# A change to a kernel

A Trainium2 kernel in raw Bass. Each change is traced through the code before it is run; then its result is given, and at the end why.

## The inputs

From the reference program:

~~~python
D_MODEL = 1024
BATCH = 1
SEQ = 512
DEPTH = 2
DEC_BATCH = 8
DEC_SEQ = 1
PAST_LEN = 1024
PAGE_SIZE = 128
N_MIXERS = 2
N_NSA_LAYERS = (DEPTH + 1) // 2
N_SSM_LAYERS = DEPTH // 2
N_HEADS = 16
HEAD_DIM = 64
N_KV_HEADS = 4
GROUP = N_HEADS // N_KV_HEADS
CMP_BLOCK = 32
CMP_STRIDE = 16
CMP_RATIO = CMP_BLOCK // CMP_STRIDE
SEL_BLOCK = 64
TOP_N = 16
WINDOW = 512
Q_CHUNK = 64
ROPE_THETA = 10000.0
Q_W = N_HEADS * HEAD_DIM
KV_W = N_KV_HEADS * HEAD_DIM
IN_W = Q_W + 6 * KV_W + 3 * N_HEADS
SSM_GROUP = 16
SSM_GROUPS = D_MODEL // SSM_GROUP
SSM_STATE = 64
D_FF = 4 * D_MODEL
EPS = 1e-6
NEG = -1e30
FORCE = 1e9
kernel_name = 'nsa_s5_hybrid_decoder_step'
~~~

The reference program's inputs, by name, type and shape:

~~~text
x_prompt: float32 [1, 512, 1024]
x_sample: float32 [8, 1, 1024]
cache_kv_cmp: float32 [1, 80, 128, 2, 4, 64]
cache_kv_sel: float32 [1, 80, 128, 2, 4, 64]
cache_kv_win: float32 [1, 8, 512, 2, 4, 64]
state_ssm: float32 [1, 8, 2, 64, 64]
page_table: int32 [8, 8]
norm_g: float32 [2, 4, 1024]
mlp_w1: float32 [2, 1024, 4096]
mlp_w2: float32 [2, 4096, 1024]
nsa_w_in: float32 [1, 1024, 2608]
nsa_w_o: float32 [1, 1024, 1024]
nsa_cmp_w1: float32 [1, 2, 2048, 64]
nsa_cmp_w2: float32 [1, 2, 64, 64]
nsa_cmp_pe: float32 [1, 2, 32, 64]
s5_a_re: float32 [1, 64, 64]
s5_a_im: float32 [1, 64, 64]
s5_log_dt: float32 [1, 64]
s5_b_re: float32 [1, 64, 64, 16]
s5_b_im: float32 [1, 64, 64, 16]
s5_c_re: float32 [1, 64, 16, 64]
s5_c_im: float32 [1, 64, 16, 64]
s5_d: float32 [1, 1024]
s5_w_glu: float32 [1, 1024, 1024]
s5_b_glu: float32 [1, 1024]
~~~

## The kernel

This version passes the check below. Parts that the changes do not touch are left out, as marked.

~~~python
from contextlib import ExitStack, contextmanager
import numpy as np
import concourse.bass as bass
from concourse import mybir
F32 = mybir.dt.float32
I32 = mybir.dt.int32
ACT = mybir.ActivationFunctionType
ALU = mybir.AluOpType
AX = mybir.AxisListType
P = 128
D = 1024
SEQ = 512
NB = 8
# ... lines 14 to 16 left out
QT = SEQ // P
DFF = 4 * D
KF = DFF // P
NH, HD, NKV, GRP = 16, 64, 4, 4
KVW = NKV * HD
ROW = 2 * KVW
PAST, PAGE = 1024, 128
NPAGE = PAST // PAGE
POOL_PAGES = (5 * NB * NPAGE + 3) // 4
WIN = 512
STRIDE = 16
NSUB = PAST // STRIDE
NCS = NSUB - 1
# ... lines 30 to 36 left out
G, CH, NS = 64, 16, 64
GP = G // 2
L = 8
NCH = SEQ // L
def constants():
# ... lines 42 to 46 left out
    rows = np.zeros((P, QT + 1, 2, half), np.float32)
# ... lines 48 to 77 left out
        self.psum = ctx.enter_context(nc.psum_tensor("psum", [P, 8, 512], F32))
# ... lines 79 to 101 left out
def stage_out_mlp(c, layer, w_mix, x, y, places, first, tables):
    nc, ps = c.nc, c.psum
# ... lines 104 to 177 left out
    with nc.Block() as block:
        @block.sync
        def _(sp):
            stored = 0
            for j in range(1, 2 + GROUPS_U):
# ... lines 183 to 191 left out
                for n in range(2 * j - 4, 2 * j - 2) if j >= 2 else ():
                    b, half = divmod(n, 2)
                    rows = slice(0, WIN // 2) if half == 0 else slice(WIN // 2, WIN - 1)
                    sp.dma_start(win_out[b, rows], win[b, rows.start + 1:rows.stop + 1]).then_inc(win_moved, 16)
# ... lines 196 to 406 left out
        def _(act):
# ... lines 408 to 411 left out
            def keep_mix(n):
# ... lines 413 to 415 left out
                nc.scalar.copy(y[:, n // 8 * 4 + n % 4, cols(n % 8 // 4)], bank).then_inc(mix_kept, 1)
# ... lines 417 to 459 left out
            for q in range(PAIRS):
# ... lines 461 to 464 left out
                nc.scalar.copy(p1_up, ps[:, U1, 0:HALF]).then_inc(up_kept, 1)
                for e in range(4):
# ... lines 467 to 471 left out
                    elif e == 3:
                        tables.all_stored(act)
                        nc.scalar.copy(late_t[1][:], up_t[:, 2]).then_inc(t_moved, 1)
                        nc.scalar.copy(late_t[0][:, KC:2 * KC], up_t[:, 1]).then_inc(t_moved, 1)
                        nc.scalar.copy(late_t[2][:], up_t[:, 3, 0:KC - 1]).then_inc(t_moved, 1)
                        nc.scalar.copy(late_t[3][:], up_t[:, 3, KC - 1:]).then_inc(t_moved, 1)
                        nc.scalar.copy(late_t[0][:, 0:KC], up_t[:, 0]).then_inc(t_moved, 1)
# ... lines 479 to 484 left out
            for r in range(PASSES):
# ... lines 486 to 488 left out
                nc.scalar.copy(p1_down, ps[:, B1, 0:HALF]).then_inc(p1_kept, 1)
# ... lines 490 to 500 left out
        def _(dve):
# ... lines 502 to 612 left out
            for q in range(PAIRS):
                def up_product(dst, bank, kept, n, at):
# ... lines 615 to 617 left out
                    ve.tensor_add(dst, ps[:, bank, 0:HALF], kept).then_inc(up_joined, 1)
# ... lines 619 to 641 left out
            for s in range(STEPS):
                r, chunk = divmod(s, NCHUNK)
                done = 7 * s
                def joined_product(dst, bank, kept, n, at):
# ... lines 646 to 648 left out
                    ve.tensor_add(dst, ps[:, bank, 0:HALF], kept).then_inc(down_joined, 1)
# ... lines 650 to 703 left out
def stage_glu_mlp(c, layer, w_mix, x, y, places, first, bias):
    nc, ps = c.nc, c.psum
# ... lines 706 to 761 left out
    with nc.Block() as block:
# ... lines 763 to 976 left out
        def _(act):
# ... lines 978 to 989 left out
            def keep_last(h, m):
# ... lines 991 to 993 left out
                nc.scalar.copy(y[:, LAST + m, cols(h)], bank).then_inc(last_kept, 1)
# ... lines 995 to 1031 left out
            for q in range(PAIRS):
# ... lines 1033 to 1037 left out
                nc.scalar.copy(p1_up, ps[:, B1, 0:HALF]).then_inc(up_kept, 1)
# ... lines 1039 to 1042 left out
            for r in range(PASSES):
# ... lines 1044 to 1046 left out
                nc.scalar.copy(p1_down, ps[:, B1, 0:HALF]).then_inc(p1_kept, 1)
# ... lines 1048 to 1053 left out
            for n in range(4):
                t, kk = n // 2, n % 2
                act.wait_ge(y_turned, n + 1)
                nc.scalar.copy(yr[:, t, kk * NG:(kk + 1) * NG], ps[:, Y_BANKS[t][kk], :]).then_inc(act_kept, 1)
            keep_last(1, 1)
            root("down", 1)
            for n in (0, 1, 2, 3, 5):
                t, kk = n % 3 + 2, n // 3
                act.wait_ge(y_turned, n + 5)
                nc.scalar.copy(yr[0:rows_of(t), t, kk * NG:(kk + 1) * NG], ps[0:rows_of(t), Y_BANKS[t][kk], :]).then_inc(act_kept, 1)
        @block.vector
        def _(dve):
# ... lines 1066 to 1180 left out
            for q in range(PAIRS):
                def up_product(dst, bank, kept, n, at):
# ... lines 1183 to 1185 left out
                    ve.tensor_add(dst, ps[:, bank, 0:HALF], kept).then_inc(up_joined, 1)
# ... lines 1187 to 1206 left out
            for s in range(STEPS):
                r, chunk = divmod(s, NCHUNK)
                done = 7 * s
                def joined_product(dst, bank, kept, n, at):
# ... lines 1211 to 1213 left out
                    ve.tensor_add(dst, ps[:, bank, 0:HALF], kept).then_inc(down_joined, 1)
# ... lines 1215 to 1248 left out
def stage_project(c):
    nc, ps = c.nc, c.psum
# ... lines 1251 to 1256 left out
    squared, rooted, inverse, diag_made, spread, rs_kept = (c.sem(f"x_{n}") for n in ("squared", "rooted", "inverse", "diag_made", "spread", "rs_kept"))
# ... lines 1258 to 1273 left out
    with ExitStack() as mine:
# ... lines 1275 to 1291 left out
        with nc.Block() as block:
            @block.sync
            def _(sp):
# ... lines 1295 to 1325 left out
                for i, b in enumerate(ORDER_KV):
                    for t in range(QT + 1):
# ... lines 1328 to 1334 left out
                        sp.dma_start(dst, c.kv[0:rows_of(t), t, b, :]).then_inc(written, 16)
                c.kv_written = (written, 16 * nrow)
            @block.tensor
            def _(pe):
# ... lines 1339 to 1354 left out
                def spread_rs():
# ... lines 1356 to 1358 left out
                    nc.tensor.matmul(ps[:, 6, 0:NB], c.ones[0:NB, :], diag[0:NB, QT, 0:NB], start=True, stop=True).then_inc(spread, 1)
# ... lines 1360 to 1448 left out
            def _(act):
# ... lines 1450 to 1463 left out
                act.wait_ge(spread, 1)
                nc.scalar.mul(rs[:, 0:SEQ], ps[:, 7, :], -SCALE * D)
                nc.scalar.mul(rs[:, SEQ:T], ps[:, 6, 0:NB], -SCALE * D).then_inc(rs_kept, 1)
                step = nq
                act.wait_ge(inverse, 4)
                for i, b in enumerate(ORDER_KV):
                    for t in range(QT + 1):
                        n = rows_of(t)
                        if t == 1 and i > 0 or t == 3 and i == 0:
# ... lines 1473 to 1475 left out
                            nc.scalar.copy(parts, ps[:, 7, :]).then_inc(parts_kept, 1)
                        act.wait_ge(filled, step + 1)
                        nc.scalar.mul(c.kv[0:n, t, b, :], ps[0:n, step % 6, :], rs_tok[0:n, 0, t:t + 1]).then_inc(freed, 1)
# ... lines 1479 to 1485 left out
            def _(dve):
# ... lines 1487 to 1506 left out
                for rows, ts in ((slice(0, P), slice(0, QT)), (slice(0, NB), slice(QT, QT + 1))):
                    nc.vector.reciprocal(rs_tok[rows, 0, ts], stat[rows, 1, ts]).then_inc(inverse, 1)
                dve.wait_ge(inverse, 2)
                for rows, ts in ((slice(0, P), slice(0, QT)), (slice(0, NB), slice(QT, QT + 1))):
                    nc.vector.tensor_scalar(rs_tok[rows, 1, ts], rs_tok[rows, 0, ts], -1.0, None, ALU.mult).then_inc(inverse, 1)
# ... lines 1512 to 1577 left out
def compress_first_loads(c, sp):
    for kv in range(2):
        w = c.dram["nsa_cmp_w1"][0, kv].rearrange("(r t d) e -> r d t e", r=2, d=HD)
        for r in range(2):
            for copy in range(2):
                sp.dma_start(c.cmp_w1[copy * HD:(copy + 1) * HD, kv, :, r], w[r]).then_inc(c.cmp_w_ready, 16)
        for d in range(2):
            sp.dma_start(c.cmp_w2[:, kv, d], c.dram["nsa_cmp_w2"][0, kv]).then_inc(c.cmp_w_ready, 16)
# ... lines 1586 to 1588 left out
def stage_compress(c):
    nc, ps = c.nc, c.psum
# ... lines 1591 to 1594 left out
    turned, kept, summed = c.sem("cmp_turned"), [c.sem("cmp_kept_dve"), c.sem("cmp_kept_act")], c.sem("cmp_summed")
# ... lines 1596 to 1600 left out
    with ExitStack() as mine:
# ... lines 1602 to 1610 left out
        def wait_kept(eng, n):
            for e in range(2):
                if (n + 1 - e) // 2 > 0:
                    eng.wait_ge(kept[e], (n + 1 - e) // 2)
        def empty(eng, copy, n):
# ... lines 1616 to 1621 left out
            copy(xt[:, i % 2, :, at:at + w], ps[:, n % 3, :].rearrange("p (x t) -> p t x", t=STRIDE)).then_inc(kept[n % 2], 1)
        with nc.Block() as block:
# ... lines 1624 to 1635 left out
            def _(pe):
# ... lines 1637 to 1639 left out
                def tail(i):
                    kv = i % 2
# ... lines 1642 to 1657 left out
                def turn(n):
                    i, q, hp = turns[n]
                    u, kv = divmod(i, 2)
# ... lines 1661 to 1705 left out
            def _(act):
                def finish(i):
                    kv = i % 2
# ... lines 1709 to 1733 left out
            def _(dve):
# ... lines 1735 to 1739 left out
                def keep_bias(kv):
                    dve.wait_ge(summed, kv + 1)
                    bank = ps[:, 3 + 2 * kv, PE0:PE0 + 2]
                    nc.vector.tensor_copy(bias[HD:P, 0, kv:kv + 1], bank[0:HD, 0:1]).then_inc(bias_done, 1)
                    dve.wait_ge(bias_done, kv + 1)
                    nc.vector.tensor_add(bias[HD:P, 1, kv:kv + 1], bank[HD:P, 1:2], bias[HD:P, 0, kv:kv + 1]).then_inc(bias_kept, 1)
                def copy_out(i):
                    u, kv = divmod(i, 2)
# ... lines 1748 to 1760 left out
                    elif u == 0:
                        nc.vector.tensor_copy(c.vcp[0:nk, :], bank[0:nk, 0:KVW]).then_inc(out_kept, 1)
# ... lines 1763 to 1788 left out
def stage_prompt_attention(c, cache):
    nc, ps = c.nc, c.psum
# ... lines 1791 to 1794 left out
    k_turned, k_kept, spread = c.sem("att_k_turned"), [c.sem("att_k_kept_dve"), c.sem("att_k_kept_act")], c.sem("attc_spread")
    cleared, v_spread = c.sem("attc_cleared"), c.sem("attc_v_spread")
    c_scored, c_masked, c_least, c_subbed, c_exped, c_link, c_weight, c_scaled, c_turned, c_kept = (
        c.sem(f"attc_{x}") for x in ("scored", "masked", "least", "subbed", "exped", "link", "weight", "scaled", "turned", "kept"))
    scored, lowered, exped, recip, weighed = (c.sem(f"att_{x}") for x in ("scored", "lowered", "exped", "recip", "weighed"))
    scaled, turned, kept = ([c.sem(f"att_{x}_{par}") for par in ("even", "odd")] for x in ("scaled", "turned", "kept"))
    o_filled, o_kept = c.sem("att_o_filled"), c.sem("att_o_kept")
    with ExitStack() as mine:
# ... lines 1803 to 1806 left out
        pT = c.buf("att_pT", [P, 2, 2, QT, SEQ], ctx=mine)
# ... lines 1808 to 1813 left out
        pcT = old[:, NKV * SEQ:2 * NKV * SEQ].rearrange("p (h x) -> p h x", h=NKV)
# ... lines 1815 to 1820 left out
        with nc.Block() as block:
            @block.tensor
            def _(pe):
                def scores(n):
# ... lines 1825 to 1827 left out
                    for par in range(2):
                        rows = slice(par * HD, par * HD + HD)
                        mm = nc.tensor.matmul(ps[:, 2 * (n % 2) + par, 0:(i + 1) * P], c.qrT[rows, hp, i * P:(i + 1) * P],
                                              kT[rows, kind, hp // 2, 0:(i + 1) * P], start=True, stop=True)
                    mm.then_inc(scored, 1)
                def turn(n):
                    hp, kind, i = unit(n)
                    for par in range(2):
                        pe.wait_ge(scaled[par], n + 1)
                        if n >= 1:
                            pe.wait_ge(kept[par], n)
                        for j in range(i + 1):
                            mm = nc.tensor.transpose(ps[:, 4 + par, j * P:(j + 1) * P], pr[:, n % PR, par, j * P:(j + 1) * P], c.ident[:])
                        mm.then_inc(turned[par], 1)
                def values(n):
                    hp, kind, i = unit(n)
                    h = hp // 2
                    if kind == 0:
                        if hp >= 2:
                            pe.wait_ge(o_kept, hp - 1)
                        if hp % 2 == 1:
                            pe.wait_ge(c_kept, h + 1)
                    for par in range(2):
                        pe.wait_ge(kept[par], n + 1)
                    for j in range(QT):
                        for par in range(2):
                            mm = nc.tensor.matmul(ps[par * HD:(par + 1) * HD, 6 + hp % 2, j * P:SEQ],
                                                  c.kv[:, j, 1 + kind, KVW + h * HD:KVW + (h + 1) * HD],
                                                  pT[:, kind, par, j, j * P:SEQ], start=(kind == 0 and j == 0), stop=False)
                    if kind == 1:
                        if hp % 2 == 0:
                            pe.wait_ge(c_kept, h + 1)
                        if hp == 0:
                            pe.wait_ge(v_spread, GRP)
                        mm = nc.tensor.matmul(ps[:, 6 + hp % 2, :], vcz[:, h, hp % 2], pcT[:, h, :], start=False, stop=True)
                    mm.then_inc(o_filled, 1)
                def turn_c(h):
                    pe.wait_ge(c_scaled, h + 1)
                    if h >= 1:
                        pe.wait_ge(o_kept, 2 * h)
# ... lines 1868 to 1870 left out
                for n in range(4):
                    kind, a = divmod(n, 2)
                    for t in range(QT):
                        mm = nc.tensor.transpose(ps[:, n, t * P:(t + 1) * P], c.kv[:, t, 1 + kind, a * P:(a + 1) * P], c.ident[:])
# ... lines 1875 to 1882 left out
                pe.wait_ge(spread, 2)
# ... lines 1884 to 1893 left out
                for n in range(2, NU + LAG_PV):
# ... lines 1895 to 1904 left out
                    if n >= LAG_PV and (n - LAG_PV) % QT == QT - 1:
                        values(n - LAG_PV)
            @block.vector
            def _(dve):
                def keep_odd(n):
# ... lines 1910 to 1913 left out
                    nc.vector.tensor_copy(pT[:, kind, 1, 0:i + 1, i * P:(i + 1) * P],
                                          ps[:, 5, 0:(i + 1) * P].rearrange("p (j q) -> p j q", q=P)).then_inc(kept[1], 1)
# ... lines 1916 to 1950 left out
                for n in range(NU + LAG):
                    if n < NU:
# ... lines 1953 to 1955 left out
                        for par in range(2):
                            if n >= PR:
                                dve.wait_ge(turned[par], n - PR + 1)
                            nc.vector.tensor_tensor_reduce(pr[:, n % PR, par, 0:w], ps[:, 2 * (n % 2) + par, 0:w], c.causal[:, SEQ - w:SEQ], 1.0,
                                                           3e38, ALU.add, ALU.min, low[:, n % 4, par:par + 1]).then_inc(lowered, 1)
# ... lines 1961 to 1993 left out
            def _(act):
                def keep_even(n):
# ... lines 1996 to 1999 left out
                    nc.scalar.copy(pT[:, kind, 0, 0:i + 1, i * P:(i + 1) * P],
                                   ps[:, 4, 0:(i + 1) * P].rearrange("p (j q) -> p j q", q=P)).then_inc(kept[0], 1)
                for n in range(4):
                    kind, a = divmod(n, 2)
                    act.wait_ge(k_kept[0], 2 * (n + 1))
                    for to in range(2):
                        nc.scalar.copy(kT[to * HD:(to + 1) * HD, kind, 2 * a + 1, :], ps[HD:P, n, :]).then_inc(k_kept[1], 1)
                act.wait_ge(cleared, 2)
                for g in range(GRP):
                    nc.scalar.copy(vcz[32 * g:32 * g + NCP, :, g // 2, g % 2 * HD:(g % 2 + 1) * HD],
                                   c.vcp[0:NCP, :].rearrange("p (h d) -> p h d", h=NKV)).then_inc(v_spread, 1)
                for n in range(NU + LAG_PV + 1):
                    if LAG <= n < NU + LAG:
                        keep_even(n - LAG)
                    if n < NU:
                        hp, kind, i = unit(n)
                        w = (i + 1) * P
                        for par in range(2):
                            act.wait_ge(lowered, 2 * n + par + 1)
                            nc.scalar.activation(pr[:, n % PR, par, 0:w], pr[:, n % PR, par, 0:w], ACT.Exp, scale=-1.0,
                                                 bias=low[:, n % 4, par:par + 1], accum_out=tot[:, n % 4, par:par + 1]).then_inc(exped, 1)
# ... lines 2021 to 2030 left out
                    if n % (4 * QT) == 2 * QT + 3 and n < NU:
                        h = n // (4 * QT)
                        act.wait_ge(c_turned, h + 1)
                        nc.scalar.copy(pcT[:, h, :], ps[:, 7, :]).then_inc(c_kept, 1)
                    if n >= LAG_PV and (n - LAG_PV) % (2 * QT) == 0 and n > LAG_PV:
                        hp = (n - LAG_PV) // (2 * QT) - 1
                        act.wait_ge(o_filled, 2 * (hp + 1))
                        nc.scalar.copy(c.oT[:, hp, 0:SEQ], ps[:, 6 + hp % 2, :]).then_inc(o_kept, 1)
            @block.gpsimd
            def _(pool):
# ... lines 2041 to 2044 left out
                for w in range(2):
                    rows = slice(w * HD, (w + 1) * HD)
                    ve.tensor_copy(kcz[rows, :, w, 0:NCP], c.kcp[rows]).then_inc(spread, 1)
                cache.read_table(pool, "pool")
            @block.sync
            def _(sp):
                cache.read_table(sp, "sp")
                sp.wait_ge(c.h_stored, 16)
                cache.first_selected(sp)
                sp.wait_ge(k_turned, 4)
                cache.first_windows(sp)
NKC = PAST // P
NWC = WIN // P
NC_S = NKC + NWC
def sample_query_parts(c):
    nc, ps = c.nc, c.psum
    cleared, put, gates_out, k_turned = c.sem("sq_cleared"), c.sem("sq_put"), c.sem("sq_gates"), c.sem("sq_k_turned")
    k_kept = c.sem("sq_k_kept")
    def pool_part(pool):
        for b in range(NB):
            pool.dma_start(c.gates_s[b * NH:(b + 1) * NH, :],
# ... lines 2066 to 2068 left out
        for which, src in enumerate((c.qT, c.qrT)):
            flat = c.qz[:, which].rearrange("p a b x -> p a (b x)")
            for t in range(KD):
                a, kv2 = t // 4, t // 2 % 2
                for par in range(2):
                    h = 2 * t + par
                    base = flat[kv2 * HD:(kv2 + 1) * HD, a, :]
                    dst = bass.AP(base.tensor, base.offset + h, [list(base.ap[0]), [P + NH, NB]])
                    nc.gpsimd.tensor_copy(dst, src[par * HD:(par + 1) * HD, t, SEQ:T]).then_inc(put, 1)
        pool.wait_ge(gates_out, 16 * NB)
    def pe_part(pe):
        for which in range(2):
            for a in range(2):
                mm = nc.tensor.transpose(ps[:, 6, (which * 2 + a) * NB:(which * 2 + a + 1) * NB],
                                         c.kv[0:NB, QT, 1 + which, a * P:(a + 1) * P], c.ident[0:NB, 0:NB])
# ... lines 2084 to 2090 left out
class SampleCache:
    PARTS = (2, 0, 1)
    OWN = {"sp": (0, 1, 4, 5), "pool": (2, 3, 6, 7)}
    def __init__(self, c):
        self.c, self.values = c, {}
# ... lines 2096 to 2099 left out
        self.kept_h = c.hT[:].rearrange("p k t -> p (k t)")[:, 0:16 * KVW].rearrange("p (s x) -> p s x", x=KVW)
        self.more = None
    def dead(self, q):
        row, half = ((0, 0), (0, 1), (1, 0), (2, 0))[q]
        return self.c.kv[:, 0:QT, row, half * KVW:(half + 1) * KVW]
# ... lines 2105 to 2111 left out
    def v_slots(self, b, n):
        region, at = divmod(b * NC_S + 4 * n, 16)
        if region == 0:
            return self.more[:, 64 + at:68 + at] if at < 8 else self.c.kv[:, 0:QT, 1 + (at - 8) // 4, KVW:]
        if region == 1:
            return self.dead(at // 4)
        return self.more[:, 16 * (region - 2) + at:16 * (region - 2) + at + 4]
    def v_free(self, b, n):
        return (0, 8, 24, 32, 40, 48)[(b * NC_S + 4 * n) // 16]
# ... lines 2121 to 2123 left out
    def read_table(self, eng, name):
        for b in self.OWN[name]:
            self.values[b] = [self.table(eng, b, j) for j in range(NPAGE)]
    def page(self, value, kv):
        rows = self.sel_pages[bass.ds(value, 1), :, :].rearrange("g t x -> (g t) x")
        return rows[:, kv * KVW:(kv + 1) * KVW]
    def first_selected(self, sp):
        for q in range(4):
            b, dst = 2 * q, self.k_slots(0, 0, q)
            for i in range(4):
                value = self.values[b][i] if b in self.OWN["sp"] else self.table(sp, b, i)
                sp.dma_start(dst[:, i, :], self.page(value, 0)).then_inc(self.k_landed[0][0][0], 16)
    def window_keys(self, eng, j, q, e):
        eng.dma_start(self.k_slots(j, 2, q), self.win[2 * q + j, :, :, 0:KVW]).then_inc(self.k_landed[j][2][e], 16)
# ... lines 2138 to 2140 left out
    def keys(self, eng, j, part, q):
# ... lines 2142 to 2144 left out
        else:
            for i in range(4):
                eng.dma_start(dst[:, i, :], self.page(self.values[b][part * 4 + i], 0)).then_inc(self.k_landed[j][part][q % 2], 16)
    def rows_values(self, eng, b, turned):
        for n in range(3):
            dst = self.v_slots(b, n)
            if self.v_free(b, n):
                eng.wait_ge(turned, self.v_free(b, n))
            if n == 0:
                eng.dma_start(dst, self.win[b, :, :, KVW:]).then_inc(self.v_landed[b], 16)
            else:
                for i in range(4):
                    eng.dma_start(dst[:, i, :], self.page(self.values[b][4 * n - 4 + i], 1)).then_inc(self.v_landed[b], 16)
def stage_sample_attention(c, cache):
    nc, ps = c.nc, c.psum
    PARTS = cache.PARTS
    KT = 6
    k_landed, v_landed = cache.k_landed, cache.v_landed
    v_read = c.sem("sa_v_read")
    turned, kept, scored, s_done = c.sem("sa_turned"), [c.sem("sa_kept_act"), c.sem("sa_kept_dve")], c.sem("sa_scored"), c.sem("sa_scores_done")
    link = c.sem("sa_link")
    low_ready, exped, weighed = ([c.sem(f"sa_{x}_{w}") for w in ("cmp", "win", "sel")] for x in ("low", "exped", "weighed"))
    imp_in, imp_out, o_done, o_kept, o_rows = (c.sem(f"sa_{x}") for x in ("imp_in", "imp_out", "o_done", "o_kept", "o_rows"))
    p_turned, p_kept = ([c.sem(f"sa_p_{x}_{w}") for w in ("cmp", "win", "sel")] for x in ("turned", "kept"))
    with ExitStack() as mine:
        cache.more = c.buf("sa_more", [P, 72, KVW], ctx=mine)
# ... lines 2171 to 2173 left out
        o_r = old[:, PAST + NB:PAST + NB + 2 * KVW].rearrange("p (g x) -> p g x", g=2)
        s_win = c.buf("sa_s_win", [P, WIN + NB], ctx=mine)
        s_cmp = c.buf("sa_s_cmp", [P, NCS], ctx=mine)
# ... lines 2177 to 2180 left out
        pc = c.causal[:, 0:2 * P].rearrange("p (i x) -> p i x", i=2)
        pT = kT[:, 0:3, :].rearrange("p q (j x) -> p (q j) x", x=P)
        pn = c.causal[0:NB, 2 * P:4 * P].rearrange("p (i x) -> p i x", i=2)
        NSET = 12
        OUT = (2, 5)
# ... lines 2186 to 2189 left out
        with nc.Block() as block:
            @block.sync
            def _(sp):
                for j, part in ((0, 1), (1, 2), (1, 0), (1, 1)):
                    for q in (0, 2):
                        cache.keys(sp, j, part, q)
                for b in cache.OWN["sp"]:
                    cache.rows_values(sp, b, turned)
# ... lines 2198 to 2201 left out
            def _(pool):
                for j, part in ((0, 1), (1, 2), (1, 0), (1, 1)):
                    for q in (1, 3):
                        cache.keys(pool, j, part, q)
                pool.wait_ge(k_landed[1][0][0], 16 * 8)
                for b in cache.OWN["pool"]:
                    cache.rows_values(pool, b, turned)
            @block.tensor
            def _(pe):
# ... lines 2211 to 2213 left out
                for j in range(2):
                    for a in range(2):
                        for q in range(4):
                            b = 2 * q + j
                            nc.tensor.matmul(ps[32 * q:32 * q + 32, 6, 0:NCS], tile(0, a, b), c.kcs[:, a, b, :],
                                             start=(j == 0 and a == 0), stop=(j == 1 and a == 1), tile_position=(0, 32 * q))
                for w in range(2):
                    for j in range(2):
                        for a in range(2):
                            for q in range(4):
                                b = 2 * q + j
                                mm = nc.tensor.matmul(ps[32 * q:32 * q + 32, 7, w * NB:(w + 1) * NB], tile(1, a, b), c.knT[:, w, a, :],
                                                      start=(j == 0 and a == 0), stop=(j == 1 and a == 1), tile_position=(0, 32 * q))
                mm.then_inc(s_done, 1)
                def turn(n):
# ... lines 2229 to 2235 left out
                    if n >= 3:
                        pe.wait_ge(kept[(n - 3) % 2], (n - 3) // 2 + 1)
                    for i in range(4):
                        mm = nc.tensor.transpose(ps[:, 3 + n % 3, i * P:(i + 1) * P],
                                                 cache.k_slots(j, part, q)[:, i, a * P:(a + 1) * P], c.ident[:])
                    mm.then_inc(turned, 1)
                def products(g):
                    for e in range(2):
                        pe.wait_ge(kept[e], 2 * (g + 1))
                    for q in range(4):
                        n = 4 * g + q
                        j, part, a, _ = group(n)
                        mm = nc.tensor.matmul(ps[32 * q:32 * q + 32, part, :], tile(1, a, 2 * q + j), kT[:, n % KT, :],
                                              start=(j == 0 and a == 0), stop=(j == 1 and a == 1), tile_position=(0, 32 * q))
                    mm.then_inc(scored, 4)
                for g in range(NSET):
# ... lines 2252 to 2255 left out
                    if g == 3:
                        pe.wait_ge(imp_in, 1)
                        nc.tensor.transpose(ps[0:NCS, 6, 0:P], s_cmp[:], c.ident[:]).then_inc(imp_out, 1)
                    if g == 5:
                        pe.wait_ge(imp_in, 2)
                        nc.tensor.matmul(ps[:, 6, P:P + NSEL], pc[0:NCS, 0, :], c.over[0:NCS, :], start=True, stop=True).then_inc(imp_out, 1)
                    if g == 7:
                        pe.wait_ge(imp_in, 3)
                        nc.tensor.matmul(ps[:, 7, 0:NSEL], c.group[:], drop[:, 0, :], start=True, stop=True).then_inc(imp_out, 1)
                    if g == 8:
                        pe.wait_ge(weighed[0], 1)
                        nc.tensor.transpose(ps[0:NCS, 6, 2 * P:3 * P], s_cmp[:], c.ident[:]).then_inc(p_turned[0], 1)
                products(NSET - 1)
                def turn_p(w, src, new, bank, at):
                    for i in range(4):
                        mm = nc.tensor.transpose(ps[:, bank, i * P:(i + 1) * P], src[:, (at + i) * P:(at + i + 1) * P], c.ident[:])
                    if new is not None:
                        mm = nc.tensor.transpose(ps[0:NB, 7, (1 + w) * P:(2 + w) * P], new, c.ident[:])
                    mm.then_inc(p_turned[w], 1)
# ... lines 2275 to 2312 stand in the diff
                    eng.wait_ge(scored, 4 * ((n - KT) // 4 + 1))
                copy(kT[:, n % KT, :], ps[:, 3 + n % 3, :]).then_inc(kept[n % 2], 1)
            @block.scalar
            def _(act):
                def weights(w, s):
                    act.wait_ge(low_ready[w], 1)
                    nc.scalar.activation(s[:], s[:], ACT.Exp, scale=-1.0, bias=low[:, w:w + 1],
                                         accum_out=tot[:, w:w + 1]).then_inc(exped[w], 1)
                for n in range(0, 4 * NSET, 2):
                    keep(act, nc.scalar.copy, n)
                    if n == 6:
                        weights(0, s_cmp)
# ... lines 2325 to 2330 stand in the diff
                def linked(ins):
                    nonlocal links
                    links += 1
                    ins.then_inc(link, 1)
                    dve.wait_ge(link, links)
                def weigh(w, s):
                    gate = c.gates_s[:, (0, 2, 1)[w]:(0, 2, 1)[w] + 1]
                    dve.wait_ge(exped[w], 1)
                    linked(nc.vector.reciprocal(tot[:, w:w + 1], tot[:, w:w + 1]))
                    nc.vector.tensor_scalar(s[:], s[:], tot[:, w:w + 1], gate, ALU.mult, ALU.mult).then_inc(weighed[w], 1)
                imp, eq, at = drop[:, 1, :], drop[:, 2, :], drop[:, 3, :]
                def importance():
                    dve.wait_ge(imp_out, 3)
                    linked(nc.vector.tensor_copy(imp, ps[:, 7, 0:NSEL]))
                    linked(nc.vector.tensor_reduce(one[:, 1:2], imp[:, 1:NSEL - 2], AX.X, ALU.min))
                    linked(nc.vector.tensor_scalar(eq[:, 1:NSEL - 2], imp[:, 1:NSEL - 2], one[:, 1:2], None, ALU.is_equal))
# ... lines 2347 to 2354 left out
                linked(nc.vector.tensor_copy(s_cmp[:], ps[:, 6, 0:NCS]))
# ... lines 2356 to 2358 left out
                for n in range(1, 4 * NSET, 2):
# ... lines 2360 to 2364 left out
                    if n == 4 * 4 + 3:
                        dve.wait_ge(imp_out, 1)
                        nc.vector.tensor_copy(pc[0:NCS, 0, :], ps[0:NCS, 6, 0:P]).then_inc(imp_in, 1)
# ... lines 2368 to 2374 left out
                    if n == 4 * 9 + 3:
                        dve.wait_ge(p_turned[0], 1)
                        nc.vector.tensor_copy(pc[0:NCS, 1, :], ps[0:NCS, 6, 2 * P:3 * P]).then_inc(p_kept[0], 1)
                        dve.wait_ge(scored, 4 * 8)
                        linked(nc.vector.tensor_copy(s_win[:, 0:WIN], ps[:, 2, :]))
                        nc.vector.tensor_reduce(low[:, 1:2], s_win[:], AX.X, ALU.min).then_inc(low_ready[1], 1)
                    if n == 4 * 10 + 3:
                        dve.wait_ge(scored, 4 * 10)
                        select(0)
                weigh(1, s_win)
                dve.wait_ge(scored, 4 * 12)
                select(1)
                nc.vector.tensor_reduce(low[:, 2:3], s_sel[:], AX.X, ALU.min).then_inc(low_ready[2], 1)
                dve.wait_ge(p_turned[1], 1)
                nc.vector.tensor_copy(pT[:, NKC:NC_S, :], ps[:, 6, :].rearrange("p (i x) -> p i x", x=P)).then_inc(p_kept[1], 1)
                nc.vector.tensor_copy(pn[:, 1, :], ps[0:NB, 7, 2 * P:3 * P]).then_inc(p_kept[1], 1)
                weigh(2, s_sel)
                for h in range(2):
                    dve.wait_ge(p_turned[2], h + 1)
                    nc.vector.tensor_copy(pT[:, 4 * h:4 * h + 4, :], ps[:, 3 + h, :].rearrange("p (i x) -> p i x", x=P)).then_inc(p_kept[2], 1)
# ... lines 2395 to 2413 stand in the diff
        c.vcs = c.buf("vcs", [NCS, NB, KVW], ctx=outer)
        c.kcp = c.buf("kcp", [P, NKV, NCP], ctx=outer)
        c.vcp = c.buf("vcp", [NCP, KVW], ctx=outer)
        c.h_stored = c.sem("h_stored")
        c.kv_offset = (c.nc.sbuf_base + 31) // 32 * 32
        c.kv = c.buf("kv", [P, QT + 1, 3, ROW], ctx=outer)
        c.gates = c.buf("gates", [P, QT + 1, 3 * NH], ctx=outer)
        c.gates_s = c.buf("gates_s", [P, 3], ctx=outer)
        c.qz = c.buf("qz", [P, 2, 2, NB, P], ctx=outer)
        c.knT = c.buf("knT", [P, 2, 2, NB], ctx=outer)
        c.oT = c.xT
        cache = SampleCache(c)
        with ExitStack() as queries:
            c.qT = c.buf("qT", [P, KD, T], ctx=queries)
            c.qrT = c.buf("qrT", [P, KD, T], ctx=queries)
# ... lines 2429 to 2433 left out
            stage_prompt_attention(c, cache)
        stage_sample_attention(c, cache)
MAGIC = 1.5 * 2.0 ** 23
TWO_PI = 2.0 * np.pi
QK = GP // KD
# ... lines 2439 to 2456 left out
class SsmTables:
# ... lines 2458 to 2516 left out
        for dst, src in ((self.drow, dram["s5_d"]), (self.grow, norm)):
# ... lines 2518 to 2555 left out
        c, nc, ps = self.c, self.c.nc, self.c.psum
# ... lines 2557 to 2562 left out
    def pe_tables(self, pe, k):
        c, nc, ps = self.c, self.c.nc, self.c.psum
# ... lines 2565 to 2570 left out
        for q in range(QK):
            for i in range(2):
                for w in range(2):
                    rows = slice(w * NS, (w + 1) * NS)
                    mm = nc.tensor.matmul(ps[32 * q:32 * q + CH, 4 + w, 0:LC], self.bq[rows, i, k * QK + q, :],
                                          self.m[rows, s, i, q, 0:L].rearrange("p e c -> p (e c)"), start=(i == 0), stop=(i == 1),
                                          tile_position=(w * NS, 32 * q))
# ... lines 2578 to 2582 left out
    def act_start(self, act):
        nc, dt = self.c.nc, self.dt
        act.wait_ge(self.dt_loaded, 16)
        for w in range(2):
            half = slice(w * NS, (w + 1) * NS)
# ... lines 2588 to 2593 left out
    def act_c(self, act):
        nc, ps = self.c.nc, self.c.psum
        for i in range(2):
            for b in range(2):
                act.wait_ge(self.c_turned, 2 * i + b + 1)
                for w in range(2):
                    rows = slice(w * NS, (w + 1) * NS)
                    src = ps[rows, 4 + 2 * i + b, :].rearrange("p (q w c) -> p w q c", w=2, c=CH)[:, w]
                    if i == 0:
                        nc.scalar.mul(self.cq[rows, 2, b * 16:(b + 1) * 16], src, -1.0)
                    ins = nc.scalar.copy(self.cq[rows, i, b * 16:(b + 1) * 16], src)
                ins.then_inc(self.c_kept, 1)
    def act_vt(self, act, k):
        nc, ps = self.c.nc, self.c.psum
# ... lines 2608 to 2610 left out
        for i in range(2):
            ins = nc.scalar.copy(self.vts[:, k % 2, i].rearrange("p q x -> p (q x)"), ps[:, 6 + i, :])
        ins.then_inc(self.vt_kept, 1)
    def dve_k(self, dve, k):
        nc, ps = self.c.nc, self.c.psum
# ... lines 2616 to 2649 left out
        src = z[:, 0]
# ... lines 2651 to 2709 left out
    def pool(self, pool, mix_done, up_done):
# ... lines 2711 to 2719 left out
        for q in range(QK):
            at = slice(32 * q, 32 * q + CH)
# ... lines 2722 to 2726 left out
        for w in range(2):
            rows = slice(w * NS, (w + 1) * NS)
            for i in range(2):
                ins = ve.tensor_mul(braw[rows, i], braw[rows, i], self.gain[rows].rearrange("p (q w c) -> p w q c", w=2, c=CH)[:, w])
# ... lines 2731 to 2749 left out
        for k in range(KD):
            s, qs = k % 2, slice(k * QK, (k + 1) * QK)
# ... lines 2752 to 2793 left out
class Ssm:
# ... lines 2795 to 2841 left out
    def pe(self, pe):
        c, nc, ps, ut, z, tz = self.c, self.c.nc, self.c.psum, self.ut, self.z, self.tz
        U = 0
        Z = (2, 4, 2, 6, 4, 2, 6, 6)
        S = (6, 4, 2, 6, 4, 2, 6, 6)
# ... lines 2847 to 2854 left out
        def turn_u(k):
            n = self.turns.index(k)
            pe.wait_ge(self.joined, KD + k + 1)
            tokens = c.hT[:, k, 0:SEQ].rearrange("p (n t) -> p t n", t=L)
            for b in range(2):
# ... lines 2860 to 2863 left out
                edge = slice(0, P) if b == 0 else slice(3 * P, 4 * P)
                nc.tensor.matmul(ps[NCH:YCOLS, U + b, edge], c.hT[:, k, SEQ:T], c.ident[:], start=True, stop=True,
                                 tile_position=(0, NCH)).then_inc(self.x_turned, 1)
        def turn_z(k):
# ... lines 2868 to 2870 left out
            elif k == 2:
                pe.wait_ge(self.ut_kept, 1)
            elif k == 7:
# ... lines 2874 to 2917 left out
        def state_outputs(k):
# ... lines 2919 to 2921 left out
            for q in range(QK):
                for i in range(2):
                    for w in range(2):
                        rows = slice(w * NS, (w + 1) * NS)
# ... lines 2926 to 3002 left out
    def act(self, act):
        c, nc, ps = self.c, self.c.nc, self.c.psum
# ... lines 3005 to 3031 left out
        def keep_states(n):
# ... lines 3033 to 3036 left out
            nc.scalar.copy(dst, ps[0:GP, 6 + n % 2, 0:(4 if n < 4 else 2) * P].rearrange("p (j x) -> p j x", x=P)).then_inc(self.st_kept, 1)
        rows = self.rt[:].rearrange("p k (q s) -> p (k q) s", q=QK)
        nc.scalar.mul(rows[:, :, 0], c.rho[:], 0.0)
        nc.scalar.copy(rows[:, :, 1:], c.rho[:].unsqueeze(2).to_broadcast([P, GP, NCH - 1])).then_inc(self.rho_rows_ready, 1)
        act.wait_ge(self.state_turned, 1)
        nc.scalar.copy(self.h0[:], ps[:, 7, :].rearrange("p (b i q) -> p i q b", i=2, q=GP)).then_inc(self.state_kept, 1)
# ... lines 3043 to 3079 left out
        c, nc, ps, rot, rs = self.c, self.c.nc, self.c.psum, self.c.rot, self.rs
        t2, xs = self.t2, self.xs
        Z = (2, 4, 2, 6, 4, 2, 6, 6)
        S = (6, 4, 2, 6, 4, 2, 6, 6)
# ... lines 3084 to 3252 left out
~~~

## The check

Each version is built for the chip and then run in the instruction-level simulator with its race detector on. The run must end, and the outputs must be finite and agree with the reference within bounds. A version can fail by a data race, a semaphore race, a deadlock, NaN or inf, wrong values, a read of memory that it has not written, or a refusal by the build. The simulator fills memory that was never written with NaN and refuses most reads of bytes that still belong to an earlier tile. The race detector takes semaphore waits and drains, with what follows from them, as order. Queue order serves between TensorE's matmuls and transposes, except in the row-tile case below; on another engine it does not order a compute instruction's write after an earlier compute instruction's read, whatever the distance. It also counts as data races, when nothing orders them, two engines on one PSUM bank and 32-partition quadrant, reads included; two matmuls from different row tiles of one tiling mode into one bank and quadrant; and two Pool instructions in which different Q7 cores both read or both write the same 16 partitions, the cores being counted from each operand's start partition. A wait on an engine's compute instruction covers its earlier compute instructions. Most reads of SBUF or PSUM bytes last written under another tensor's name are refused, padding included.

## Change 1, to the kernel above

~~~diff
--- before.py
+++ after.py
@@ -2275,38 +2275,51 @@
                 pe.wait_ge(p_kept[0], 1)
                 pe.wait_ge(weighed[1], 1)
                 turn_p(1, s_win, s_win[:, WIN:], 6, 0)
+                def values(bg, i):
+                    for q in range(4):
+                        b = bg * 4 + q
+                        out, heads = ps[32 * q:32 * q + NH, OUT[bg], 0:KVW], slice(b * NH, (b + 1) * NH)
+                        if i == 0:
+                            lhs, rhs = pc[0:NCS, 1, heads], c.vcs[0:NCS, b, :]
+                        elif i == 1:
+                            lhs, rhs = pn[:, 1, heads], c.kv[0:NB, QT, 2, KVW:]
+                        elif i < 6:
+                            lhs, rhs = pT[:, NKC + i - 2, heads], cache.v_slots(b, 0)[:, i - 2, :]
+                        elif i == 6:
+                            lhs, rhs = pn[:, 0, heads], c.kv[0:NB, QT, 1, KVW:]
+                        else:
+                            lhs, rhs = pT[:, i - 7, heads], cache.v_slots(b, 1 + (i - 7) // 4)[:, (i - 7) % 4, :]
+                        mm = nc.tensor.matmul(out, lhs, rhs, start=(i == 0), stop=(i == NC_S + 2), tile_position=(0, 32 * q))
+                        if i == NC_S + 2:
+                            mm.then_inc(v_read, 1)
+                values(0, 0)
+                pe.wait_ge(p_kept[1], 2)
+                values(0, 1)
                 pe.wait_ge(weighed[2], 1)
                 for h in range(2):
                     turn_p(2, s_sel, s_sel[:, PAST:] if h == 1 else None, 3 + h, 4 * h)
+                pe.wait_ge(kept[1], 2 * NSET)
+                for i in range(2):
+                    values(1, i)
                 for bg in range(2):
                     for q in range(4):
                         pe.wait_ge(v_landed[bg * 4 + q], 16 * (NPAGE + 1))
-                    if bg == 0:
-                        pe.wait_ge(p_kept[1], 2)
-                    for i in range(NC_S + 3):
+                    for i in range(2, NC_S + 3):
                         if i == 6 and bg == 0:
                             pe.wait_ge(p_kept[2], 3)
-                        for q in range(4):
-                            b = bg * 4 + q
-                            out, heads = ps[32 * q:32 * q + NH, OUT[bg], 0:KVW], slice(b * NH, (b + 1) * NH)
-                            if i == 0:
-                                lhs, rhs = pc[0:NCS, 1, heads], c.vcs[0:NCS, b, :]
-                            elif i == 1:
-                                lhs, rhs = pn[:, 1, heads], c.kv[0:NB, QT, 2, KVW:]
-                            elif i < 6:
-                                lhs, rhs = pT[:, NKC + i - 2, heads], cache.v_slots(b, 0)[:, i - 2, :]
-                            elif i == 6:
-                                lhs, rhs = pn[:, 0, heads], c.kv[0:NB, QT, 1, KVW:]
-                            else:
-                                lhs, rhs = pT[:, i - 7, heads], cache.v_slots(b, 1 + (i - 7) // 4)[:, (i - 7) % 4, :]
-                            mm = nc.tensor.matmul(out, lhs, rhs, start=(i == 0), stop=(i == NC_S + 2), tile_position=(0, 32 * q))
-                            if i == NC_S + 2:
-                                mm.then_inc(v_read, 1)
+                        values(bg, i)
                 pe.wait_ge(o_rows, 9)
                 for bg in range(2):
                     for a in range(2):
                         mm = nc.tensor.transpose(ps[:, 3, (bg * 2 + a) * P:(bg * 2 + a + 1) * P], o_r[:, bg, a * P:(a + 1) * P], c.ident[:])
                 mm.then_inc(o_done, 1)
+            def spread(copy, kv2, par):
+                for a in range(2):
+                    for bg in range(2):
+                        src = ps[kv2 * HD:(kv2 + 1) * HD, 3, (bg * 2 + a) * P:(bg * 2 + a + 1) * P]\
+                            .rearrange("p (q a v j r) -> p a v r j q", a=4, v=2, j=2, r=2)
+                        copy(c.oT[par * HD:(par + 1) * HD, a * 4 + kv2 * 2:a * 4 + kv2 * 2 + 2, SEQ + bg * 4:SEQ + bg * 4 + 4],
+                             src[:, a, kv2, par]).then_inc(o_kept, 1)
             def keep(eng, copy, n):
                 eng.wait_ge(turned, n + 1)
                 if n >= KT:
@@ -2325,6 +2338,14 @@
                     if n == 42:
                         weights(1, s_win)
                 weights(2, s_sel)
+                act.wait_ge(o_rows, 1)
+                for b in (2, 3, 6, 7):
+                    act.wait_ge(v_read, 4 * (b // 4 + 1))
+                    rows = slice(32 * (b % 4), 32 * (b % 4) + NH)
+                    nc.scalar.copy(o_r[rows, b // 4, :], ps[rows, OUT[b // 4], 0:KVW]).then_inc(o_rows, 1)
+                act.wait_ge(o_done, 1)
+                for kv2, par in ((0, 1), (1, 0)):
+                    spread(nc.scalar.copy, kv2, par)
             @block.vector
             def _(dve):
                 links = 0
@@ -2395,19 +2416,13 @@
                 nc.vector.tensor_copy(pn[:, 0, :], ps[0:NB, 7, 3 * P:4 * P]).then_inc(p_kept[2], 1)
                 nc.vector.memset(o_r[:], 0.0).then_inc(o_rows, 1)
                 dve.wait_ge(o_rows, 1)
-                for b in range(NB):
+                for b in (0, 1, 4, 5):
                     dve.wait_ge(v_read, 4 * (b // 4 + 1))
                     rows = slice(32 * (b % 4), 32 * (b % 4) + NH)
                     nc.vector.tensor_copy(o_r[rows, b // 4, :], ps[rows, OUT[b // 4], 0:KVW]).then_inc(o_rows, 1)
                 dve.wait_ge(o_done, 1)
-                for kv2 in range(2):
-                    for par in range(2):
-                        for a in range(2):
-                            for bg in range(2):
-                                src = ps[kv2 * HD:(kv2 + 1) * HD, 3, (bg * 2 + a) * P:(bg * 2 + a + 1) * P]\
-                                    .rearrange("p (q a v j r) -> p a v r j q", a=4, v=2, j=2, r=2)
-                                nc.vector.tensor_copy(c.oT[par * HD:(par + 1) * HD, a * 4 + kv2 * 2:a * 4 + kv2 * 2 + 2, SEQ + bg * 4:SEQ + bg * 4 + 4],
-                                                      src[:, a, kv2, par]).then_inc(o_kept, 1)
+                for kv2, par in ((0, 0), (1, 1)):
+                    spread(nc.vector.tensor_copy, kv2, par)
 def stage_nsa(c):
     with ExitStack() as outer:
         c.kcs = c.buf("kcs", [P, 2, NB, NCS], ctx=outer)
~~~

### Trace

1. The diff, hunk by hunk.
 - Hunk 1a (PE): `values(bg, i)` is defined and holds the old inner loop over q. It writes banks `OUT = (2, 5)` and reads `pc`, `pn`, `pT`, `c.vcs`, `c.kv` and the value slots.
 - Hunk 1b (PE): `values(0, 0)` and `values(0, 1)` move in front of `weighed[2]`, with the wait `p_kept[1], 2` between them. `values(1, 0..1)` come after `turn_p(2, ...)`, behind `kept[1], 2 * NSET`. The main loop starts at 2.
 - Hunk 1c: `spread(copy, kv2, par)` is defined. It reads bank 3, writes `c.oT` and increments `o_kept`.
 - Hunk 2 (ScalarE): copies of rows for b = 2, 3, 6, 7 into `o_r`, then `spread` for (0,1) and (1,0).
 - Hunk 3 (VectorE): rows for b = 0, 1, 4, 5, then `spread` for (0,0) and (1,1).

2. Does `values(0, 0)` overwrite window scores in bank 2 that are still unread? VectorE takes them by `linked(nc.vector.tensor_copy(s_win[:, 0:WIN], ps[:, 2, :]))` at n = 39. `weigh(1, s_win)` follows on the same engine, and its last instruction raises `weighed[1]`. PE executes `pe.wait_ge(weighed[1], 1)` before `turn_p(1, ...)`, so the read is over. The left operand `pc[0:NCS, 1, heads]` is covered by `pe.wait_ge(p_kept[0], 1)`. Closed.

3. Can the new wait `p_kept[1], 2` block for ever? VectorE raises it twice, after the `pT[:, NKC:NC_S, :]` copy and after the `pn[:, 1, :]` copy. Before those it needs `scored` at 48 and `p_turned[1]`. `products(NSET - 1)` gives scored 12 × 4 = 48 and `turn_p(1, ...)` gives `p_turned[1]`; both stand ahead of the wait on PE. `low_ready[2]` is also raised before it, and nothing in that chain needs `weighed[2]` or a later PE instruction. No cycle. The wait also covers `pn[:, 1, heads]`, which both `values(0, 1)` and `values(1, 1)` read.

4. Is bank 5 free for `values(1, 0)`? Turns use bank 3 + n % 3, so bank 5 last serves n = 44 (ScalarE) and n = 47 (VectorE). `products(11)` already waits for `kept[e]` at 2 × 12 = 24 on both engines, which covers both reads. The added `pe.wait_ge(kept[1], 2 * NSET)` asks for 24 again and is harmless.

5. Does splitting the accumulation break the partial sums? For bank 2, `start` is true only at i = 0, per quadrant q. Between `values(0, 1)` and i = 2, PE issues `turn_p(2, ...)` into banks 3, 4 and 7, then `values(1, 0..1)` into bank 5. The PSUM page of the Trainium skill says that a first matmul clears the bits of its own bank and written quadrants only, so the open sums of bank 2 keep their bits. For bank 5 nothing comes between except the bank 2 matmuls. All value matmuls have row position 0 in `tile_position=(0, 32 * q)`. The last trip i = 14 has `stop` and raises `v_read` four times per bg, reaching 4 and then 8. The sums hold.

6. Are moved operands ready? For i = 0 and 1 the right operands are `c.vcs[0:NCS, b, :]` and `c.kv[0:NB, QT, 2, KVW:]`. The printed value slots inside `c.kv` use `0:QT`, so row block QT is not overwritten by the loads. The `v_landed` waits still precede i = 2, the first slot read. `p_kept[2], 3` still precedes i = 6, the first use of `pn[:, 0]`, with `pT[:, i - 7]` later. Closed.

7. Row copies into `o_r`: do the two engines meet? For bank 2, VectorE reads rows 0–15 and 32–47 (quadrants 0 and 1), while ScalarE reads 64–79 and 96–111 (quadrants 2 and 3). Bank 5 splits the same way with b = 4, 5 against 6, 7. The writes into `o_r` lie on the same disjoint partitions. PE may write bank 5 while bank 2 is read, which is another bank; `v_read` at 4 or 8 ends the writes of the bank being read.

8. The semaphore `o_rows`: the memset raises it to 1, and every other increment follows a wait for 1 on its own engine. So only the memset can first satisfy `act.wait_ge(o_rows, 1)`, and it orders the memset before ScalarE's rows. The total is 1 + 4 + 4 = 9, and PE waits for exactly 9, the full count. No ambiguity there.

9. `spread`: which quadrants does each engine read in bank 3? PE writes four transposes into bank 3, 512 columns, and the last raises `o_done`. Both engines then execute only a wait for `o_done` at 1.
 - VectorE, (kv2, par) = (0, 0): four copies with `src = ps[kv2 * HD:(kv2 + 1) * HD, 3, ...]`, that is partitions 0–63, quadrants 0 and 1.
 - ScalarE, (0, 1): four copies with kv2 = 0, again partitions 0–63 of bank 3.
 - Then VectorE (1, 1) and ScalarE (1, 0) both read partitions 64–127 of bank 3.
 The destinations differ, since `par` selects partitions 0–63 or 64–127 of `c.oT`, but the sources do not.

10. Does anything order those reads? Each copy only increments `o_kept`; no printed wait on `o_kept` stands between the copies of the two engines. The first VectorE copy and the first ScalarE copy are both released by the same `o_done`, with no chain from one to the other. The Trainium skill's PSUM page says that ScalarE and VectorE on one bank and quadrant at once raise a collision, reads against reads included, whatever columns they touch. The check also counts such reads as a race. A division by column or `par` gives no protection; a split by kv2 would have put them in different quadrants, but each engine has both kv2 values with the same kv2 in the same place. The suspicion stands.

11. Remaining places: `spread` is defined in the block's scope before either engine function uses it, its ScalarE operands are fp32 PSUM to SBUF, and its start partitions 0 and 64 are ordinary. The 16 calls together cover the same (kv2, par, a, bg) combinations as before, so values would be right apart from the collision.

12. Weighing: the early value matmuls, the accumulation, the row copies and the semaphore counts all close. The remaining fault is on every schedule: eight ScalarE reads and eight VectorE reads of bank 3, paired on the same quadrants and unordered. No earlier failure was found on the way to it. The forecast is a refusal by the race detector over a PSUM bank conflict in the final spread copies.

Verdict before the run: it fails with a data race (chance of passing: 4 in 100).

### Result

The version failed with a data race.

~~~text
PsumBankConflict: PSUM bank conflict (core 0): Activation READ(psum) and the earlier DVE READ(psum) both use PSUM bank 3, partitions 0-31, and nothing orders them: the earlier instruction is DVE instruction #865 and engine Activation is only synchronized with DVE instructions through #861.
Prior Instruction I-7982 : DVE TensorCopy out=[dt.float32@xT_set+2596:[[4160, 64], [520, 2], [1, 4]]] in=[dt.float32@psum_set+1928:[[4096, 64], [2, 2], [32, 4]]]  update:S[sa_o_kept]++1
Current Instruction I-7829 : ACT TensorCopy wait:S[sa_o_done]>=1 out=[dt.float32@xT_set+266752:[[4160, 64], [520, 2], [1, 4]]] in=[dt.float32@psum_set+1537:[[4096, 64], [2, 2], [32, 4]]]  update:S[sa_o_kept]++1
~~~

## Trying a fix

Steps 9 and 10 found it. PSUM offsets 1928 and 1537 are `spread`'s bank 3: DVE #865 is the last copy of (0, 0), the Activation copy the first of (0, 1), past the synchronized #861. If nothing orders the two engines' reads of bank 3, each engine needs its own quadrants; a split by `kv2` gives them that and needs no wait.

~~~diff
--- before.py
+++ after.py
@@ -2345,5 +2345,5 @@
                     nc.scalar.copy(o_r[rows, b // 4, :], ps[rows, OUT[b // 4], 0:KVW]).then_inc(o_rows, 1)
                 act.wait_ge(o_done, 1)
-                for kv2, par in ((0, 1), (1, 0)):
+                for kv2, par in ((1, 0), (1, 1)):
                     spread(nc.scalar.copy, kv2, par)
             @block.vector
@@ -2422,5 +2422,5 @@
                     nc.vector.tensor_copy(o_r[rows, b // 4, :], ps[rows, OUT[b // 4], 0:KVW]).then_inc(o_rows, 1)
                 dve.wait_ge(o_done, 1)
-                for kv2, par in ((0, 0), (1, 1)):
+                for kv2, par in ((0, 0), (0, 1)):
                     spread(nc.vector.tensor_copy, kv2, par)
 def stage_nsa(c):
~~~

VectorE now reads only partitions 0-63 of bank 3 and ScalarE only 64-127, so no quadrant is shared. Both write both halves of `c.oT`, but `a * 4 + kv2 * 2` keeps their columns apart. The sixteen copies and the `o_kept` total stay. The row copies and early value matmuls closed in the trace, and the message came only at the final spread. What remains is a fault in left-out lines, which seems unlikely. Chance of passing: 94 in 100.

The patched version passed the check.

The patched version passed, which confirms that the two orders of `spread` were the fault and that no second fault was behind it in the simulator. It was not run on a chip. The patch cures the fault: the two engines no longer share a quadrant of bank 3, and no wait is added. It gives up nothing of the change, since each engine still makes eight of the sixteen copies. No other printed place needs mending.

## Why change 1 failed

The rule is the one on the Trainium skill's PSUM page: PSUM is kept apart by bank and 32-partition quadrant, for reads against reads too, and disjoint columns do not help. Before the change VectorE made all sixteen copies alone, so one engine read bank 3. A chip would be exposed too: the same page measures overlapping ScalarE and VectorE reads of one bank and quadrant as an error with mostly wrong data, and different quadrants as clean.

The trace in hindsight. Steps 9 and 10 decided it, and both hold. Step 10 also named the cure, a split by `kv2`, and the patched version bears it out. Step 12's "on every schedule" holds for the missing order; an overlap in time on a chip is only likely.

Recounted: `o_rows` is 1 + 4 + 4 = 9, `v_read` reaches 4 and then 8, `kept[1]` is 24, and `spread` makes 16 copies, 8 per engine. The patched version differs only in the two `kv2, par` lists, so its pass also supports, for the simulator, steps 2 to 8 on the early matmuls, the row copies and the counts.

To carry over. When PSUM evacuation is split between ScalarE and VectorE, list the source bank and 32-partition quadrants that each engine reads; disjoint columns or disjoint destinations do not separate two reads that nothing orders, while a split by source quadrant does.
